# A change to a kernel

A Trainium2 kernel in Tile. Each change is traced through the code before it is run; then its result is given, and at the end why.

## The inputs

From the reference program:

~~~python
D_MODEL = 2048
BATCH = 1
SEQ = 256
DEPTH = 1
CHUNK = 64
Q_BLOCK = 128
N_MEM = 256
SB_HEADS = 8
SB_HEAD_DIM = 128
DSA_HEADS = 8
DSA_HEAD_DIM = 128
IDX_HEADS = 8
IDX_HEAD_DIM = 64
DSA_TOPK_MAX = 256
MEM_HEADS = 4
MEM_HEAD_DIM = 256
N_BRANCH = 3
SB_W = SB_HEADS * SB_HEAD_DIM
DSA_W = DSA_HEADS * DSA_HEAD_DIM
MEM_W = MEM_HEADS * MEM_HEAD_DIM
BRANCH_WIDTH = 1024
IDX_Q_W = IDX_HEADS * IDX_HEAD_DIM
GATE_W = N_BRANCH * D_MODEL
D_IN = 3 * SB_W + 3 * DSA_W + MEM_W + IDX_Q_W + IDX_HEAD_DIM + IDX_HEADS + GATE_W
D_FF = 5504
CONV_WIDTH = 3
ROPE_THETA = 10000.0
NORM_EPS = 1e-6
kernel_name = "hybrid_sb_dsa_mem_convffn_block"
_drawn_inputs = setup_inputs
def setup_inputs(seed: int = 0) -> dict:
    key = jax.random.key(seed)
    ks = jax.random.split(key, 20)
    f32 = jnp.float32
    nrm = lambda k, shape, s: jax.random.normal(k, shape, f32) * s
    gain = lambda k, shape: 1.0 + 0.02 * jax.random.normal(k, shape, f32)
    offset = jax.random.randint(ks[2], (BATCH, 1), 0, 64, dtype=jnp.int32) * CHUNK
    positions = offset + jnp.arange(SEQ, dtype=jnp.int32)[None, :]
    return {
        "x": nrm(ks[0], (BATCH, SEQ, D_MODEL), 1.0),
        "mem": nrm(ks[1], (BATCH, N_MEM, D_MODEL), 1.0),
        "positions": positions,
        "attn_norm": gain(ks[3], (DEPTH, D_MODEL)),
        "mem_norm": gain(ks[4], (DEPTH, D_MODEL)),
        "w_in": nrm(ks[5], (DEPTH, D_MODEL, D_IN), D_MODEL ** -0.5),
        "b_gate": nrm(ks[6], (DEPTH, GATE_W), 0.02),
        "dsa_q_norm": gain(ks[7], (DEPTH, DSA_HEAD_DIM)),
        "dsa_k_norm": gain(ks[8], (DEPTH, DSA_HEAD_DIM)),
        "mem_q_norm": gain(ks[9], (DEPTH, MEM_HEAD_DIM)),
        "mem_k_norm": gain(ks[10], (DEPTH, MEM_HEAD_DIM)),
        "w_mem_kv": nrm(ks[11], (DEPTH, D_MODEL, 2 * MEM_W), D_MODEL ** -0.5),
        "w_branch": nrm(ks[12], (DEPTH, N_BRANCH, BRANCH_WIDTH, D_MODEL), BRANCH_WIDTH ** -0.5),
        "w_out": nrm(ks[13], (DEPTH, D_MODEL, D_MODEL), D_MODEL ** -0.5),
        "ffn_norm": gain(ks[14], (DEPTH, D_MODEL)),
        "w_up": nrm(ks[15], (DEPTH, D_MODEL, 2 * D_FF), D_MODEL ** -0.5),
        "conv_w": nrm(ks[16], (DEPTH, CONV_WIDTH, 2 * D_FF), CONV_WIDTH ** -0.5),
        "conv_b": nrm(ks[17], (DEPTH, 2 * D_FF), 0.02),
        "w_down": nrm(ks[18], (DEPTH, D_FF, D_MODEL), D_FF ** -0.5),
    }
def setup_inputs(seed=0):
    import zlib
    import numpy as np
    out = dict(_drawn_inputs(seed))
    spreads = {}
    factors = {'attn_norm': 3.13,
     'mem_norm': 8.0,
     'b_gate': 8.0,
     'dsa_q_norm': 8.0,
     'dsa_k_norm': 8.0,
     'mem_q_norm': 8.0,
     'mem_k_norm': 8.0,
     'ffn_norm': 3.916,
     'conv_b': 4.083}
    for name, (base, spread) in spreads.items():
        noise = np.random.default_rng([zlib.crc32(name.encode()), seed]).standard_normal(out[name].shape)
        drawn = base * np.exp(spread * noise) if base else spread * noise
        out[name] = __import__('jax').numpy.asarray(drawn.astype(out[name].dtype))
    for name, factor in factors.items():
        out[name] = (out[name] * factor).astype(out[name].dtype)
    return out
~~~

## The kernel

This version passes the check below. Parts that the changes do not touch are left out, as marked.

~~~python
import math
from contextlib import ExitStack
import concourse.bass as bass
import concourse.tile as tile
from concourse import mybir
from concourse.masks import make_identity
from concourse._compat import with_exitstack
F32 = mybir.dt.float32
F32R = mybir.dt.float32r
BF16 = mybir.dt.bfloat16
I32 = mybir.dt.int32
AF = mybir.ActivationFunctionType
ALU = mybir.AluOpType
AX = mybir.AxisListType
P = 128
D = 2048
T = 256
M = 256
KD = D // P
# ... lines 20 to 26 stand in the diff
ATTN_G, MEM_G, FFN_G, B_GATE, CONV_W, CONV_B, MQ_G, MK_G, N_PRM = 0, 16, 32, 48, 96, 354, 440, 442, 444
TWO_PI = 2.0 * math.pi
C1 = 3217.0 / 512.0
C2 = round((TWO_PI - C1) * 2.0 ** 27) / 2.0 ** 27
# ... lines 31 to 41 stand in the diff
    wraw = ctx.enter_context(tc.tile_pool(name="wraw", bufs=4))
# ... lines 43 to 88 stand in the diff
    nc.scalar.dma_start(pos_i, pos)
    inv_sb = const.tile([P, 96], F32, name="inv_sb")
    nc.scalar.dma_start(inv_sb, bcast_rows(inv, 96))
    gqk_sb = const.tile([P, 2, P], F32, name="gqk_sb")
    nc.scalar.dma_start(gqk_sb, bcast_rows(gqk, 2 * P))
    ident = const.tile([P, P], F32, name="ident")
    make_identity(nc, ident)
    ident_bf = const.tile([P, P], BF16, name="ident_bf")
    nc.gpsimd.tensor_copy(ident_bf, ident)
    smask = const.tile([P, P], BF16, name="smask")
# ... lines 99 to 110 stand in the diff
    nc.vector.tensor_scalar_mul(hb, prm_sb[:, B_GATE:B_GATE + 48], 0.5)
    def rsqrt(pool, v, n):
        y = pool.tile([P, n], F32, name="rs_y")
        t = pool.tile([P, n], F32, name="rs_t")
        nc.vector.tensor_scalar(y.bitcast(I32), v.bitcast(I32), -0.5, 1597463007.0, op0=ALU.mult, op1=ALU.add)
        for _ in range(3):
            nc.vector.scalar_tensor_tensor(t, y, -0.5, v, op0=ALU.mult, op1=ALU.mult)
# ... lines 118 to 134 stand in the diff
        for tt in range(2):
            nc.tensor.transpose(pb[:, tt * P:(tt + 1) * P], r[:, tt:tt + 1].to_broadcast([P, P]), ident)
        o = pool.tile([P, T], F32, name=name)
# ... lines 138 to 164 stand in the diff
        mv = h8("mv").rearrange("p (m c) -> p m c", c=1024)
        def heads256(ps, g0, dst, b0, r=None, r2=None):
            for tt in range(2):
# ... lines 168 to 174 stand in the diff
                    nc.vector.tensor_scalar(v, ss, r2[:, tt:tt + 1], 1.0 / 256, op0=ALU.mult, op1=ALU.mult)
                    nc.vector.tensor_scalar_add(v, v, EPS)
                else:
                    nc.vector.tensor_scalar(v, ss, 1.0 / 256, EPS, op0=ALU.mult, op1=ALU.add)
                y = rsqrt(sp, v, 2)
                if r is not None:
# ... lines 181 to 187 stand in the diff
                    nc.tensor.transpose(pt[:, b * P:(b + 1) * P], nat[:, b * P:(b + 1) * P], ident)
                pv = pt.rearrange("p (h d t) -> p h d t", h=2, d=2)
# ... lines 190 to 215 stand in the diff
        def softmax_tail(e, seg, sums):
            r = sp.tile([P, 2], F32, name="rsum")
            nc.vector.reciprocal(r, sums)
            for tt, (a, b) in enumerate(seg):
                nc.vector.tensor_scalar(e[:, a:b], e[:, a:b], r[:, tt:tt + 1], None, op0=ALU.mult)
# ... lines 221 to 261 stand in the diff
        for tt in range(2):
            nc.vector.tensor_scalar(ang[:, tt * 96:(tt + 1) * 96], inv_sb, posf[:, tt:tt + 1], None, op0=ALU.mult)
        n_ = tp.tile([P, 192], F32, name="n_", bufs=1)
        nh = tp.tile([P, 192], F32, name="nh", bufs=1)
        nl = tp.tile([P, 192], F32, name="nl", bufs=1)
        nc.vector.tensor_scalar(n_, ang, 1.0 / TWO_PI, MAGIC, op0=ALU.mult, op1=ALU.add)
        nc.vector.tensor_scalar_add(n_, n_, -MAGIC)
# ... lines 269 to 271 left out
        for c_, m_ in ((C1, nh), (C1, nl), (C2, nh), (C2, nl), (C3, n_)):
            nc.vector.scalar_tensor_tensor(ang, m_, -c_, ang, op0=ALU.mult, op1=ALU.add)
        sh, ch, ab = nh, nl, n_
        nc.scalar.activation(sh, ang, AF.Sin, scale=0.5)
# ... lines 276 to 284 left out
        for i, nm in enumerate(("q", "k")):
            tb = tp.tile([P, 2, 4, 64], F32, name="tab_" + nm, bufs=1)
            for tt in range(2):
                g1, g2 = gqk_sb[:, i, 0:64], gqk_sb[:, i, 64:128]
                nc.vector.tensor_mul(tb[:, tt, 0, :], g1, cs[:, tt, 0:64])
                nc.vector.tensor_mul(tb[:, tt, 1, :], g2, sn[:, tt, 0:64])
                nc.vector.tensor_mul(tb[:, tt, 2, :], g2, cs[:, tt, 0:64])
# ... lines 292 to 298 stand in the diff
            def v(i):
                return tmp[:, i, :w].rearrange("p (h d) -> p h d", d=half)
            x1, x2 = src[:, :, 0:half], src[:, :, half:2 * half]
            nc.vector.tensor_mul(v(0), x1, b(c1))
            nc.vector.tensor_mul(v(1), x2, b(s2))
            nc.vector.tensor_mul(v(2), x2, b(c2))
# ... lines 305 to 332 stand in the diff
            nc.scalar.activation(kz[:, :, tt * P:(tt + 1) * P], pt[:, :256].rearrange("p (z t) -> p z t", t=P), AF.Copy)
        dq = h8("dqT").rearrange("p (h t) -> p h t", t=T)
        dk = h8("dkT").rearrange("p (h t) -> p h t", t=T)
# ... lines 336 to 347 stand in the diff
                    y = rsqrt(sp, v, 4)
# ... lines 349 to 355 stand in the diff
                    for h in range(4):
                        nc.tensor.transpose(pt[:, h * P:(h + 1) * P], nat[:, h * P:(h + 1) * P], ident)
# ... lines 358 to 366 stand in the diff
            sc = tp.tile([P, T], F32, name="sc", bufs=1)
            per = 512 // nk
            for g in range(8 // per):
                pl = pa.tile([P, 512], F32, name="s", bufs=2)
                for j in range(per):
                    h = g * per + j
                    mm(pl[:, j * nk:(j + 1) * nk], qiT[:, h // 2, tt * P:(tt + 1) * P], kz[:, h % 2, :nk], True, True)
# ... lines 374 to 385 left out
            for r in range(TOPK // 8):
                m8 = sp.tile([P, 8], F32, name="m8")
                nc.vector.max(out=m8, in_=cur[:, :nk])
                nxt = tp.tile([P, T], F32, name="cur")
                nc.vector.match_replace(out=nxt[:, :nk], in_to_replace=m8, in_values=cur[:, :nk], imm_value=-3.4e38)
                cur = nxt
# ... lines 392 to 398 stand in the diff
            mm(pS[:, 0:128], dq[:, h, 0:P], dk[:, h, 0:P], True, True)
            mm(pS[:, 128:384], dq[:, h, P:T], dk[:, h, :], True, True)
            e = tp.tile([P, 512], F32, name="e")[:, :384]
            nc.vector.scalar_tensor_tensor(e, pS[:, :384], P ** -0.5, sel, op0=ALU.mult, op1=ALU.add)
            mx = sp.tile([P, 2], F32, name="mx")
            for tt, (a, b) in enumerate(seg):
                nc.vector.reduce_max(mx[:, tt:tt + 1], e[:, a:b], axis=AX.X)
            nc.vector.tensor_scalar_mul(mx, mx, -1.0)
            sums = sp.tile([P, 2], F32, name="sums")
            for tt, (a, b) in enumerate(seg):
                nc.scalar.activation(e[:, a:b], e[:, a:b], AF.Exp, bias=mx[:, tt:tt + 1],
                                     accum_out=sums[:, tt:tt + 1])
            softmax_tail(e, seg, sums)
            pt = pa.tile([P, 512], F32, name="t")
            nc.tensor.transpose(pt[:, 0:128], e[:, 0:128], ident)
            nc.tensor.transpose(pt[:, 128:256], e[:, 128:256], ident)
            nc.tensor.transpose(pt[:, 256:384], e[:, 256:384], ident)
            pT = tp.tile([P, 512], F32, name="pT")
# ... lines 417 to 436 stand in the diff
            mm(pz[:, 256:384], sk[:, h, P:T], sq[:, h, P:T], False, False)
            mm(pz[:, 0:128], ident_bf, smask, False, False)
            mm(pz[:, 256:384], ident_bf, smask, False, True)
            az = tp.tile([P, 512], F32, name="e")[:, :384]
            nc.scalar.activation(az, pz[:, :384], AF.Abs)
            nc.scalar.activation(az, az, AF.Exp, scale=-1.0)
            nc.scalar.activation(az, az, AF.Ln, bias=1.0)
            nc.vector.scalar_tensor_tensor(az, pz[:, :384], 0.0, az, op0=ALU.max, op1=ALU.add)
            ah = tp.tile([P, 384], F32R, name="ah")
            al = tp.tile([P, 384], F32R, name="al")
            nc.scalar.activation(ah, az, AF.Copy)
            nc.vector.tensor_sub(al, az, ah.bitcast(F32))
            for i, a_ in enumerate((ah, al)):
                mm(pz[:, 0:256], tri[:, 0, :], a_[:, 0:256], False, False)
                mm(pz[:, 128:256], tri[:, 1, :], a_[:, 256:384], False, False)
                mm(pz[:, 256:384], tri[:, 0, :], a_[:, 256:384], False, i == 1)
            pT = tp.tile([P, 512], F32, name="pT")
# ... lines 454 to 501 stand in the diff
                x2.append(xr)
            for q in range(2):
                pt = pa.tile([P, 2, T], F32, name="t")
                for k in range(2):
                    for tt in range(2):
                        nc.tensor.transpose(pt[:, k, tt * P:(tt + 1) * P],
# ... lines 508 to 516 stand in the diff
        r2 = rsqrt(const, v, 2)
        r2b = bcast_cols(const, r2, "r2b")
# ... lines 519 to 539 stand in the diff
                                         bias=col(CONV_B + blk))
                    nc.vector.scalar_tensor_tensor(cv[:, b, :], u[:, b, 1:T + 1], col(CONV_W + 86 + blk), cv[:, b, :],
                                                   op0=ALU.mult, op1=ALU.add)
                    nc.vector.scalar_tensor_tensor(cv[:, b, :], u[:, b, 0:T], col(CONV_W + blk), cv[:, b, :],
                                                   op0=ALU.mult, op1=ALU.add)
                conv.append(cv)
# ... lines 546 to 564 stand in the diff
    import concourse.bacc as bacc
    from concourse.bass_utils import run_bass_kernel_spmd
    c = np.ascontiguousarray
    x, mem, positions = np.asarray(x)[0], np.asarray(mem)[0], np.asarray(positions)[0]
# ... lines 569 to 583 stand in the diff
            for n in _ORDER]
    out = nc.dram_tensor("out_0", (T, D), F32, kind="ExternalOutput").ap()
    with tile.TileContext(nc) as tc:
        hybrid_block(tc, *args, out)
    r = run_bass_kernel_spmd(nc, [{f"in_{n}": a for n, a in arrays.items()}], core_ids=[0])
    return r.results[0]["out_0"].reshape(1, T, D)
~~~

## The check

Each version is built for the chip and then run in the instruction-level simulator with its race detector on. The run must end, and the outputs must be finite and agree with the reference within bounds. A version can fail by a data race, a semaphore race, a deadlock, NaN or inf, wrong values, a read of memory that it has not written, or a refusal by the build. The simulator fills memory that was never written with NaN and refuses most reads of bytes that still belong to an earlier tile. Tile gives a tile its slot at its first write; tiles of one tag take their slots in the order in which the code first writes them, while other ready work may be reordered; a deadlock over slots is found when the kernel is built.

## Change 1, to the kernel above

~~~diff
--- before.py
+++ after.py
@@ -20,7 +20,6 @@
 DFF = 5504
 NFF = DFF // P
 EPS = 1e-6
-KT = 2
 TOPK = 64
 CHUNK = 64
 QA, KA, VA, QB, KB, VB, QM, QI, GL = 0, 1024, 2048, 3072, 4096, 5120, 6144, 7168, 7752
@@ -31,11 +30,36 @@
 C3 = TWO_PI - C1 - C2
 MAGIC = 12582912.0
 NEG = -1.0e30
+def weight_chunks():
+    for c in range(4):
+        yield "kv", KD, c * 512, 512
+    for base, n in ((QM, 1024), (QI, 512), (QI + 512, 72), (KB, 1024), (QB, 1024), (VB, 1024)):
+        for c in range(0, n, 512):
+            yield "in", KD, base + c, min(512, n - c)
+    for br in (2, 1, 0):
+        for c in range(0, D, 256):
+            yield "in", KD, GL + br * D + c, 256
+            yield "b%d" % br, D // 2 // P, c, 256
+        if br == 2:
+            for base, n in ((KA, 256), (QA, 256), (VA, 512)):
+                for c in range(0, 1024, n):
+                    yield "in", KD, base + c, n
+    for c in range(4):
+        yield "out", KD, c * 512, 512
+    for c in range(0, DFF, 256):
+        for half in range(2):
+            yield "up", KD, half * DFF + c, min(256, DFF - c)
+    for c in range(4):
+        yield "down", NFF, c * 512, 512
+def weight_tiles():
+    for name, nk, c0, n in weight_chunks():
+        kt = min(8, 1024 // n)
+        for j in range(0, nk, kt):
+            yield name, j, min(kt, nk - j), c0, n
 def bcast_rows(ap, n):
     return bass.AP(tensor=ap.tensor, offset=ap.offset, ap=[[0, P], [1, n]])
 @with_exitstack
-def hybrid_block(ctx: ExitStack, tc: tile.TileContext, x, xT, mem, memT, pos, inv, prm, gqk,
-                 w_in, w_mem_kv, w_branch, w_out, w_up, w_down, out):
+def hybrid_block(ctx: ExitStack, tc: tile.TileContext, x, xT, mem, memT, pos, inv, prm, gqk, wts, out):
     nc = tc.nc
     PSUM = bass.MemoryType.PSUM
     const = ctx.enter_context(tc.tile_pool(name="const", bufs=1))
@@ -43,46 +67,51 @@
     whl = ctx.enter_context(tc.tile_pool(name="whl", bufs=3))
     xp = ctx.enter_context(tc.tile_pool(name="xp", bufs=1))
     dram = ctx.enter_context(tc.tile_pool(name="dram", bufs=1, space=bass.MemoryType.DRAM))
-    pj = ctx.enter_context(tc.tile_pool(name="pj", bufs=4, space=PSUM))
+    pj = ctx.enter_context(tc.tile_pool(name="pj", bufs=2, space=PSUM))
     pa = ctx.enter_context(tc.tile_pool(name="pa", bufs=1, space=PSUM))
     def mm(o, l, r, start, stop):
         nc.tensor.matmul(o, l, r, start=start, stop=stop, skip_group_check=True)
-    def raw_tile():
-        return wraw.tile([P, KT, 512], F32, name="raw")
-    def w_tiles(w, nk, c0, n):
-        for j in range(0, nk, KT):
-            kn = min(KT, nk - j)
-            raw = raw_tile()
-            nc.sync.dma_start(raw[:, :kn, :n],
-                              w[j * P:(j + kn) * P, c0:c0 + n].rearrange("(k p) c -> p k c", p=P))
-            hi = whl.tile([P, KT, 512], F32R, name="whi")
-            lo = whl.tile([P, KT, 512], F32R, name="wlo")
+    tiles = enumerate(weight_tiles())
+    def w_tiles(name, nk, c0, n):
+        j = 0
+        while j < nk:
+            at, (name_, j_, kn, c0_, n_) = next(tiles)
+            assert (name_, j_, c0_, n_) == (name, j, c0, n), (name, j, c0, n)
+            raw = wraw.tile([P, 1024], F32, name="raw")
+            nc.sync.dma_start(raw[:, :kn * n], wts[at, :, :kn * n])
+            hi = whl.tile([P, 1024], F32R, name="whi")
+            lo = whl.tile([P, 1024], F32R, name="wlo")
             with tc.high_priority():
-                nc.scalar.activation(hi[:, :kn, :n], raw[:, :kn, :n], AF.Copy)
-                nc.vector.tensor_sub(lo[:, :kn, :n], raw[:, :kn, :n], hi[:, :kn, :n].bitcast(F32))
+                nc.scalar.activation(hi[:, :kn * n], raw[:, :kn * n], AF.Copy)
+                nc.vector.tensor_sub(lo[:, :kn * n], raw[:, :kn * n], hi[:, :kn * n].bitcast(F32))
             for k in range(kn):
-                yield j + k, hi[:, k, :n], lo[:, k, :n]
-    def proj_rows(ah, al, w, nk, c0, n):
-        ps = [pj.tile([P, 512], F32, name="pj") for _ in range(2)]
-        for kt, hi, lo in w_tiles(w, nk, c0, n):
+                yield j + k, hi[:, k * n:(k + 1) * n], lo[:, k * n:(k + 1) * n]
+            j += kn
+    def proj_rows(a, name, nk, c0, n):
+        ps = pj.tile([P, 2, 512], F32, name="pj")
+        for kt, hi, lo in w_tiles(name, nk, c0, n):
             for tt in range(2):
-                lh = ah(kt)[:, tt * P:(tt + 1) * P]
-                ll = al(kt)[:, tt * P:(tt + 1) * P]
-                mm(ps[tt][:, :n], lh, hi, kt == 0, False)
-                mm(ps[tt][:, :n], lh, lo, False, False)
-                mm(ps[tt][:, :n], ll, hi, False, kt == nk - 1)
+                d = ps[:, tt, :n]
+                lh, ll = (a[:, kt, i, tt * P:(tt + 1) * P] for i in range(2))
+                mm(d, lh, hi, kt == 0, False)
+                mm(d, lh, lo, False, False)
+                mm(d, ll, hi, False, kt == nk - 1)
         return ps
-    def proj_cols(ah, al, w, nk, c0, n):
-        nb = n // P
-        ps = [pj.tile([P, 2, T], F32, name="pj") for _ in range((nb + 1) // 2)]
-        for kt, hi, lo in w_tiles(w, nk, c0, n):
-            for b in range(nb):
-                d = ps[b // 2][:, b % 2, :]
+    def proj_cols(a, name, nk, c0, n):
+        ps = pj.tile([P, 2, 2, T], F32, name="pj")
+        for kt, hi, lo in w_tiles(name, nk, c0, n):
+            for b in range(n // P):
                 wh, wl = hi[:, b * P:(b + 1) * P], lo[:, b * P:(b + 1) * P]
-                mm(d, wh, ah(kt), kt == 0 and b % 2 == 0, False)
-                mm(d, wh, al(kt), False, False)
-                mm(d, wl, ah(kt), False, kt == nk - 1)
+                mm(ps[:, b], wh, a[:, kt], kt == 0, False)
+                mm(ps[:, b, 0, :], wl, a[:, kt, 0, :], False, kt == nk - 1)
         return ps
+    def split(dst, src, scale=1.0):
+        nc.scalar.activation(dst[..., 0, :], src, AF.Copy, scale=scale)
+        if isinstance(scale, float) and scale == 1.0:
+            nc.vector.tensor_sub(dst[..., 1, :], src, dst[..., 0, :].bitcast(F32))
+        else:
+            nc.vector.scalar_tensor_tensor(dst[..., 1, :], src, scale, dst[..., 0, :].bitcast(F32),
+                                           op0=ALU.mult, op1=ALU.subtract)
     prm_sb = const.tile([P, N_PRM], F32, name="prm_sb")
     nc.scalar.dma_start(prm_sb, prm)
     pos_i = const.tile([P, 2], I32, name="pos_i")
@@ -99,12 +128,6 @@
     nc.gpsimd.memset(smask, 0.0)
     nc.gpsimd.affine_select(out=smask, in_=smask, compare_op=ALU.is_gt, fill=NEG, base=0,
                             pattern=[[1, P]], channel_multiplier=-1)
-    tri_f = const.tile([P, 2, P], F32, name="tri_f")
-    nc.gpsimd.memset(tri_f, -1.0)
-    nc.gpsimd.affine_select(out=tri_f[:, 0, :], in_=tri_f[:, 0, :], compare_op=ALU.is_ge, fill=0.0, base=0,
-                            pattern=[[-1, P]], channel_multiplier=1)
-    tri = const.tile([P, 2, P], F32R, name="tri")
-    nc.vector.tensor_copy(tri, tri_f)
     def col(i):
         return prm_sb[:, i:i + 1]
     hb = const.tile([P, 48], F32, name="hb")
@@ -118,17 +141,14 @@
             nc.vector.tensor_mul(t, t, y)
             nc.vector.scalar_tensor_tensor(y, t, 1.5, y, op0=ALU.add, op1=ALU.mult)
         return y
-    def row_rstd(pool, src):
-        ss = pool.tile([P, 2, 2], F32, name="ss")
+    def row_rstd(pool, rows, src):
+        ss = pool.tile([P, 2], F32, name="ss")
         for tt in range(2):
-            for h in range(2):
-                nat = raw_tile().rearrange("p k c -> p (k c)")
-                nc.sync.dma_start(nat, src[tt * P:(tt + 1) * P, h * 1024:(h + 1) * 1024])
-                junk = pool.tile([P, 1024], BF16, name="junk")
-                nc.scalar.activation(junk, nat, AF.Square, accum_out=ss[:, tt, h:h + 1])
+            nat = rows.tile([P, D], F32, name="nat_rows", tag="h8")
+            nc.scalar.dma_start(nat, src[tt * P:(tt + 1) * P, :])
+            nc.scalar.activation(nat, nat, AF.Square, accum_out=ss[:, tt:tt + 1])
         v = pool.tile([P, 2], F32, name="msq")
-        nc.vector.tensor_add(v, ss[:, :, 0], ss[:, :, 1])
-        nc.vector.tensor_scalar(v, v, 1.0 / D, EPS, op0=ALU.mult, op1=ALU.add)
+        nc.vector.tensor_scalar(v, ss, 1.0 / D, EPS, op0=ALU.mult, op1=ALU.add)
         return rsqrt(pool, v, 2)
     def bcast_cols(pool, r, name):
         pb = pa.tile([P, 512], F32, name="t")
@@ -138,27 +158,31 @@
         nc.vector.tensor_copy(o, pb[:, :T])
         return o
     x2d = dram.tile([T, D], F32, name="x2d")
-    xh = xp.tile([P, KD, T], F32R, name="xh")
-    xl = xp.tile([P, KD, T], F32R, name="xl")
+    xc = xp.tile([P, KD, 2, T], F32R, name="xc")
     with ExitStack() as actx:
-        hp = actx.enter_context(tc.tile_pool(name="hp", bufs=8))
+        hp = actx.enter_context(tc.tile_pool(name="hp", bufs=6))
+        op = actx.enter_context(tc.tile_pool(name="op", bufs=2))
         sp = actx.enter_context(tc.tile_pool(name="sp", bufs=2))
         t5 = actx.enter_context(tc.tile_pool(name="t5", bufs=2))
+        tg = actx.enter_context(tc.tile_pool(name="tg", bufs=2))
+        tri_f = t5.tile([P, 512], F32, name="nat")[:, :256].rearrange("p (a b) -> p a b", b=P)
+        nc.gpsimd.memset(tri_f, -1.0)
+        nc.gpsimd.affine_select(out=tri_f[:, 0, :], in_=tri_f[:, 0, :], compare_op=ALU.is_ge, fill=0.0, base=0,
+                                pattern=[[-1, P]], channel_multiplier=1)
+        tri = const.tile([P, 2, P], F32R, name="tri")
+        nc.vector.tensor_copy(tri, tri_f)
         def h8(name):
             return hp.tile([P, 2048], F32, name=name, tag="h8")
         mctx = ExitStack()
         yp = mctx.enter_context(tc.tile_pool(name="yp", bufs=1))
-        mh = yp.tile([P, KD, M], F32R, name="mh")
-        ml = yp.tile([P, KD, M], F32R, name="ml")
-        for q in range(4):
-            piece = raw_tile().rearrange("p a b -> p (a b)").rearrange("p (k t) -> p k t", t=M)
-            nc.sync.dma_start(piece, memT[4 * q * P:4 * (q + 1) * P, :].rearrange("(k p) t -> p k t", p=P))
-            for k in range(4):
-                kt = 4 * q + k
-                nc.scalar.activation(mh[:, kt, :], piece[:, k, :], AF.Copy, scale=col(MEM_G + kt))
-                nc.vector.scalar_tensor_tensor(ml[:, kt, :], piece[:, k, :], col(MEM_G + kt),
-                                               mh[:, kt, :].bitcast(F32), op0=ALU.mult, op1=ALU.subtract)
-        rmem = row_rstd(yp, mem)
+        mc = yp.tile([P, KD, 2, M], F32R, name="mc")
+        mf = op.tile([P, KD, M], F32, name="mf", tag="oc")
+        pieces = ((0, 1), (1, 4), (4, 8), (8, 12), (12, 16))
+        for a, b in pieces:
+            nc.scalar.dma_start(mf[:, a:b, :], memT[a * P:b * P, :].rearrange("(k p) t -> p k t", p=P))
+        for kt in range(KD):
+            split(mc[:, kt], mf[:, kt, :], col(MEM_G + kt))
+        rmem = row_rstd(yp, hp, mem)
         rmem2 = yp.tile([P, 2], F32, name="rmem2")
         nc.vector.tensor_mul(rmem2, rmem, rmem)
         mkT = h8("mkT").rearrange("p (b t) -> p b t", t=M)
@@ -168,7 +192,7 @@
                 ss = sp.tile([P, 2], F32, name="ss2")
                 junk = t5.tile([P, 512], BF16, name="junk5")
                 for h in range(2):
-                    nc.scalar.activation(junk[:, h * 256:(h + 1) * 256], ps[tt][:, h * 256:(h + 1) * 256], AF.Square,
+                    nc.scalar.activation(junk[:, h * 256:(h + 1) * 256], ps[:, tt, h * 256:(h + 1) * 256], AF.Square,
                                          accum_out=ss[:, h:h + 1])
                 v = sp.tile([P, 2], F32, name="v2")
                 if r is not None:
@@ -181,7 +205,7 @@
                     nc.vector.tensor_scalar(y, y, r[:, tt:tt + 1], None, op0=ALU.mult)
                 nat = t5.tile([P, 512], F32, name="nat")
                 for h in range(2):
-                    nc.vector.tensor_scalar(nat[:, h * 256:(h + 1) * 256], ps[tt][:, h * 256:(h + 1) * 256],
+                    nc.vector.tensor_scalar(nat[:, h * 256:(h + 1) * 256], ps[:, tt, h * 256:(h + 1) * 256],
                                             y[:, h:h + 1], None, op0=ALU.mult)
                 pt = pa.tile([P, 512], F32, name="t")
                 for b in range(4):
@@ -190,26 +214,27 @@
                 for d in range(2):
                     nc.scalar.activation(dst[:, b0 + d:b0 + 4:2, tt * P:(tt + 1) * P], pv[:, :, d, :], AF.Copy,
                                          scale=col(g0 + d))
-        mhf, mlf = (lambda kt: mh[:, kt, :]), (lambda kt: ml[:, kt, :])
+        def normalize_x():
+            rx = row_rstd(sp, hp, x)
+            rxb = bcast_cols(yp, rx, "rxb")
+            xf = op.tile([P, KD, T], F32, name="xf", tag="oc")
+            for a, b in pieces[2:]:
+                a = 0 if a == 4 else a
+                nc.scalar.dma_start(xf[:, a:b, :], xT[a * P:b * P, :].rearrange("(k p) t -> p k t", p=P))
+            for kt in range(KD):
+                nc.vector.scalar_tensor_tensor(xf[:, kt, :], xf[:, kt, :], col(ATTN_G + kt), rxb,
+                                               op0=ALU.mult, op1=ALU.mult)
+            for q in range(4):
+                split(xc[:, 4 * q:4 * q + 4], xf[:, 4 * q:4 * q + 4, :])
         for c in range(2):
-            ps = proj_rows(mhf, mlf, w_mem_kv, KD, c * 512, 512)
+            ps = proj_rows(mc, "kv", KD, c * 512, 512)
+            if c == 0:
+                normalize_x()
             heads256(ps, MK_G, mkT, 4 * c, rmem, rmem2)
         for c in range(2):
-            ps = proj_rows(mhf, mlf, w_mem_kv, KD, 1024 + c * 512, 512)
+            ps = proj_rows(mc, "kv", KD, 1024 + c * 512, 512)
             for mt in range(2):
-                nc.scalar.activation(mv[:, mt, c * 512:(c + 1) * 512], ps[mt], AF.Copy, scale=rmem[:, mt:mt + 1])
-        rx = row_rstd(yp, x)
-        rxb = bcast_cols(yp, rx, "rxb")
-        for q in range(4):
-            piece = raw_tile().rearrange("p a b -> p (a b)").rearrange("p (k t) -> p k t", t=T)
-            nc.sync.dma_start(piece, xT[4 * q * P:4 * (q + 1) * P, :].rearrange("(k p) t -> p k t", p=P))
-            for k in range(4):
-                nc.vector.scalar_tensor_tensor(piece[:, k, :], piece[:, k, :], col(ATTN_G + 4 * q + k), rxb,
-                                               op0=ALU.mult, op1=ALU.mult)
-            s = slice(4 * q, 4 * q + 4)
-            nc.scalar.activation(xh[:, s, :], piece, AF.Copy)
-            nc.vector.tensor_sub(xl[:, s, :], piece, xh[:, s, :].bitcast(F32))
-        xhf, xlf = (lambda kt: xh[:, kt, :]), (lambda kt: xl[:, kt, :])
+                nc.scalar.activation(mv[:, mt, c * 512:(c + 1) * 512], ps[:, mt], AF.Copy, scale=rmem[:, mt:mt + 1])
         mctx.close()
         tctx = ExitStack()
         tp = tctx.enter_context(tc.tile_pool(name="tp", bufs=2))
@@ -221,41 +246,6 @@
         def weighted_values(o, pt, v_of):
             mm(o, v_of(0), pt[:, 0:T], True, False)
             mm(o[:, P:T], v_of(1), pt[:, T:T + P], False, True)
-        mqT = h8("mqT").rearrange("p (b t) -> p b t", t=T)
-        for c in range(2):
-            ps = proj_rows(xhf, xlf, w_in, KD, QM + c * 512, 512)
-            heads256(ps, MQ_G, mqT, 4 * c)
-        om = h8("om").rearrange("p (b t) -> p b t", t=T)
-        seg = ((0, 256), (256, 512))
-        scl = 256 ** -0.5
-        for h in range(4):
-            pS = pa.tile([P, 512], F32, name="s", bufs=2)
-            for tt, (a, b) in enumerate(seg):
-                for d in range(2):
-                    mm(pS[:, a:b], mqT[:, 2 * h + d, tt * P:(tt + 1) * P], mkT[:, 2 * h + d, :],
-                       tt == 0 and d == 0, d == 1)
-            mx = sp.tile([P, 2], F32, name="mx")
-            nc.vector.reduce_max(mx, pS.rearrange("p (a b) -> p a b", b=256), axis=AX.X)
-            nc.vector.tensor_scalar_mul(mx, mx, -scl)
-            e = tp.tile([P, 512], F32, name="e")
-            sums = sp.tile([P, 2], F32, name="sums")
-            for tt, (a, b) in enumerate(seg):
-                nc.scalar.activation(e[:, a:b], pS[:, a:b], AF.Exp, bias=mx[:, tt:tt + 1], scale=scl,
-                                     accum_out=sums[:, tt:tt + 1])
-            softmax_tail(e, seg, sums)
-            pt = pa.tile([P, 512], F32, name="t")
-            for mt in range(2):
-                for tt in range(2):
-                    nc.tensor.transpose(pt[:, mt * 256 + tt * P:mt * 256 + (tt + 1) * P],
-                                        e[:, tt * 256 + mt * P:tt * 256 + (mt + 1) * P], ident)
-            pT = tp.tile([P, 512], F32, name="pT")
-            nc.scalar.activation(pT, pt, AF.Copy)
-            for d in range(2):
-                po = pa.tile([P, T], F32, name="o")
-                for mt in range(2):
-                    mm(po, mv[:, mt, h * 256 + d * P:h * 256 + (d + 1) * P], pT[:, mt * 256:(mt + 1) * 256],
-                       mt == 0, mt == 1)
-                nc.vector.tensor_copy(om[:, 2 * h + d, :], po)
         posf = sp.tile([P, 2], F32, name="posf")
         nc.vector.tensor_copy(posf, pos_i)
         ang = tp.tile([P, 192], F32, name="ang", bufs=1)
@@ -292,7 +282,7 @@
                 nc.vector.tensor_mul(tb[:, tt, 3, :], g1, sn[:, tt, 0:64])
             tabs[nm] = tb
         def rope(dst, src, c1, s2, c2, s1, nh_, half):
-            tmp = tp.tile([P, 4, 256], F32, name="rt")
+            tmp = tp.tile([P, 4, 256], F32, name="rt", bufs=1)
             w = nh_ * half
             def b(t):
                 return t.unsqueeze(1).to_broadcast([P, nh_, half])
@@ -305,28 +295,88 @@
             nc.vector.tensor_mul(v(3), x1, b(s1))
             nc.vector.tensor_sub(dst[:, :, 0:half], v(0), v(1))
             nc.vector.tensor_add(dst[:, :, half:2 * half], v(2), v(3))
+        mqT = h8("mqT").rearrange("p (b t) -> p b t", t=T)
+        for c in range(2):
+            ps = proj_rows(xc, "in", KD, QM + c * 512, 512)
+            heads256(ps, MQ_G, mqT, 4 * c)
+        om = op.tile([P, 8, 2, T], F32R, name="om", tag="oc")
+        seg = ((0, 256), (256, 512))
+        scl = 256 ** -0.5
+        for h in range(4):
+            pS = pa.tile([P, 512], F32, name="s", bufs=2)
+            for tt, (a, b) in enumerate(seg):
+                for d in range(2):
+                    mm(pS[:, a:b], mqT[:, 2 * h + d, tt * P:(tt + 1) * P], mkT[:, 2 * h + d, :],
+                       tt == 0 and d == 0, d == 1)
+            mx = sp.tile([P, 2], F32, name="mx")
+            nc.vector.reduce_max(mx, pS.rearrange("p (a b) -> p a b", b=256), axis=AX.X)
+            nc.vector.tensor_scalar_mul(mx, mx, -scl)
+            e = tp.tile([P, 512], F32, name="e")
+            sums = sp.tile([P, 2], F32, name="sums")
+            for tt, (a, b) in enumerate(seg):
+                nc.scalar.activation(e[:, a:b], pS[:, a:b], AF.Exp, bias=mx[:, tt:tt + 1], scale=scl,
+                                     accum_out=sums[:, tt:tt + 1])
+            softmax_tail(e, seg, sums)
+            pt = pa.tile([P, 512], F32, name="t")
+            for mt in range(2):
+                for tt in range(2):
+                    nc.tensor.transpose(pt[:, mt * 256 + tt * P:mt * 256 + (tt + 1) * P],
+                                        e[:, tt * 256 + mt * P:tt * 256 + (mt + 1) * P], ident)
+            pT = tp.tile([P, 512], F32, name="pT")
+            nc.scalar.activation(pT, pt, AF.Copy)
+            for d in range(2):
+                po = pa.tile([P, T], F32, name="o")
+                for mt in range(2):
+                    mm(po, mv[:, mt, h * 256 + d * P:h * 256 + (d + 1) * P], pT[:, mt * 256:(mt + 1) * 256],
+                       mt == 0, mt == 1)
+                split(om[:, 2 * h + d], po)
+        acc = []
+        def merge(br, o, then=None):
+            first = not acc
+            if first:
+                acc.extend(h8("acc").rearrange("p (b t) -> p b t", t=T) for _ in range(2))
+            for c in range(8):
+                pg = proj_cols(xc, "in", KD, GL + br * D + c * 256, 256)
+                th = tg.tile([P, 2, T], F32, name="th")
+                nc.scalar.activation(th, pg[:, :, 1, :], AF.Copy)
+                nc.vector.tensor_add(th, pg[:, :, 0, :], th)
+                for b in range(2):
+                    i = br * 16 + c * 2 + b
+                    nc.scalar.activation(th[:, b, :], th[:, b, :], AF.Tanh, scale=0.5, bias=hb[:, i:i + 1])
+                pb = proj_cols(o, "b%d" % br, 8, c * 256, 256)
+                a_ = acc[c // 4][:, (c % 4) * 2:(c % 4) * 2 + 2, :]
+                t_ = tg.tile([P, 2, T], F32, name="pbr", bufs=2)
+                nc.scalar.activation(t_, pb[:, :, 1, :], AF.Copy)
+                nc.vector.tensor_add(t_, pb[:, :, 0, :], t_)
+                if first:
+                    nc.vector.scalar_tensor_tensor(a_, th, 1.0, t_, op0=ALU.add, op1=ALU.mult)
+                    continue
+                nc.vector.scalar_tensor_tensor(t_, th, 1.0, t_, op0=ALU.add, op1=ALU.mult)
+                nc.vector.tensor_add(a_, a_, t_)
+                if then is not None:
+                    then(slice(2 * c, 2 * c + 2), a_)
         qiT = hp.tile([P, 2048], F32, name="qiT", tag="h8").rearrange("p (b t) -> p b t", t=512)[:, :, :T]
         kz = tp.tile([P, 2, T], F32, name="kz", bufs=1)
         wsc = tp.tile([P, 2, 8], F32, name="wsc", bufs=1)
-        ps = proj_rows(xhf, xlf, w_in, KD, QI, 512)
+        ps = proj_rows(xc, "in", KD, QI, 512)
         for tt in range(2):
             c_, s_ = cs[:, tt, 64:96], sn[:, tt, 64:96]
             nat = t5.tile([P, 512], F32, name="nat")
-            rope(nat.rearrange("p (h d) -> p h d", d=64), ps[tt].rearrange("p (h d) -> p h d", d=64),
+            rope(nat.rearrange("p (h d) -> p h d", d=64), ps[:, tt].rearrange("p (h d) -> p h d", d=64),
                  c_, s_, c_, s_, 8, 32)
             pt = pa.tile([P, 512], F32, name="t")
             for b in range(4):
                 nc.tensor.transpose(pt[:, b * P:(b + 1) * P], nat[:, b * P:(b + 1) * P], ident)
             nc.scalar.activation(qiT[:, :, tt * P:(tt + 1) * P], pt.rearrange("p (b t) -> p b t", t=P), AF.Copy)
-        ps = proj_rows(xhf, xlf, w_in, KD, QI + 512, 72)
+        ps = proj_rows(xc, "in", KD, QI + 512, 72)
         for tt in range(2):
             c_, s_ = cs[:, tt, 64:96], sn[:, tt, 64:96]
             nat = t5.tile([P, 512], F32, name="nat")
             kn = nat[:, :256].rearrange("p (z d) -> p z d", d=P)
             nc.vector.memset(nat[:, :256], 0.0)
-            rope(kn[:, 0:1, 0:64], ps[tt][:, 0:64].unsqueeze(1), c_, s_, c_, s_, 1, 32)
+            rope(kn[:, 0:1, 0:64], ps[:, tt, 0:64].unsqueeze(1), c_, s_, c_, s_, 1, 32)
             nc.vector.tensor_copy(kn[:, 1, 64:128], kn[:, 0, 0:64])
-            nc.vector.tensor_scalar_mul(wsc[:, tt, :], ps[tt][:, 64:72], 8.0 ** -0.5 * 64.0 ** -0.5)
+            nc.vector.tensor_scalar_mul(wsc[:, tt, :], ps[:, tt, 64:72], 8.0 ** -0.5 * 64.0 ** -0.5)
             pt = pa.tile([P, 512], F32, name="t")
             for z in range(2):
                 nc.tensor.transpose(pt[:, z * P:(z + 1) * P], kn[:, z, :], ident)
@@ -336,12 +386,12 @@
         dv = h8("dv").rearrange("p (m c) -> p m c", c=1024)
         for nm, base, dst in (("k", KB, dk), ("q", QB, dq)):
             for c in range(2):
-                ps = proj_rows(xhf, xlf, w_in, KD, base + c * 512, 512)
+                ps = proj_rows(xc, "in", KD, base + c * 512, 512)
                 for tt in range(2):
                     ss = sp.tile([P, 4], F32, name="ss4")
                     junk = t5.tile([P, 512], BF16, name="junk5")
                     for h in range(4):
-                        nc.scalar.activation(junk[:, h * P:(h + 1) * P], ps[tt][:, h * P:(h + 1) * P], AF.Square,
+                        nc.scalar.activation(junk[:, h * P:(h + 1) * P], ps[:, tt, h * P:(h + 1) * P], AF.Square,
                                              accum_out=ss[:, h:h + 1])
                     v = sp.tile([P, 4], F32, name="v4")
                     nc.vector.tensor_scalar(v, ss, 1.0 / P, EPS, op0=ALU.mult, op1=ALU.add)
@@ -349,7 +399,7 @@
                     nat = t5.tile([P, 512], F32, name="nat")
                     nv = nat.rearrange("p (h d) -> p h d", d=P)
                     tb = tabs[nm]
-                    rope(nv, ps[tt].rearrange("p (h d) -> p h d", d=P),
+                    rope(nv, ps[:, tt].rearrange("p (h d) -> p h d", d=P),
                          tb[:, tt, 0, :], tb[:, tt, 1, :], tb[:, tt, 2, :], tb[:, tt, 3, :], 4, 64)
                     nc.vector.tensor_mul(nv, nv, y.unsqueeze(2).to_broadcast([P, 4, P]))
                     pt = pa.tile([P, 512], F32, name="t")
@@ -358,9 +408,9 @@
                     nc.scalar.activation(dst[:, 4 * c:4 * c + 4, tt * P:(tt + 1) * P],
                                          pt.rearrange("p (h t) -> p h t", t=P), AF.Copy)
         for c in range(2):
-            ps = proj_rows(xhf, xlf, w_in, KD, VB + c * 512, 512)
+            ps = proj_rows(xc, "in", KD, VB + c * 512, 512)
             for mt in range(2):
-                nc.scalar.activation(dv[:, mt, c * 512:(c + 1) * 512], ps[mt], AF.Copy)
+                nc.scalar.activation(dv[:, mt, c * 512:(c + 1) * 512], ps[:, mt], AF.Copy)
         sel = tp.tile([P, 384], F32, name="sel", bufs=1)
         for tt in range(2):
             nk = P * (tt + 1)
@@ -392,7 +442,7 @@
             s_ = sel[:, 0:128] if tt == 0 else sel[:, 128:384]
             nc.vector.tensor_tensor(s_, cur[:, :nk], sc[:, :nk], op=ALU.is_equal)
             nc.vector.tensor_scalar_mul(s_, s_, NEG)
-        od = h8("od").rearrange("p (h t) -> p h t", t=T)
+        od = op.tile([P, 8, 2, T], F32R, name="od", tag="oc")
         seg = ((0, 128), (128, 384))
         for h in range(8):
             pS = pa.tile([P, 512], F32, name="s", bufs=2)
@@ -417,20 +467,22 @@
             nc.scalar.activation(pT[:, :384], pt[:, :384], AF.Copy)
             po = pa.tile([P, T], F32, name="o")
             weighted_values(po, pT, lambda s: dv[:, s, h * P:(h + 1) * P])
-            nc.vector.tensor_copy(od[:, h, :], po)
+            split(od[:, h], po)
+        merge(2, om)
         sq = h8("sqT").rearrange("p (h t) -> p h t", t=T)
         sk = h8("skT").rearrange("p (h t) -> p h t", t=T)
         sv = h8("sv").rearrange("p (m c) -> p m c", c=1024)
         for base, dst, scl in ((KA, sk, 1.0), (QA, sq, P ** -0.5)):
-            for c in range(2):
-                ps = proj_cols(xhf, xlf, w_in, KD, base + c * 512, 512)
-                for b in range(2):
-                    nc.scalar.activation(dst[:, 4 * c + 2 * b:4 * c + 2 * b + 2, :], ps[b], AF.Copy, scale=scl)
+            for c in range(4):
+                ps = proj_cols(xc, "in", KD, base + c * 256, 256)
+                d = dst[:, 2 * c:2 * c + 2, :]
+                nc.scalar.activation(d, ps[:, :, 1, :], AF.Copy, scale=scl)
+                nc.vector.scalar_tensor_tensor(d, ps[:, :, 0, :], scl, d, op0=ALU.mult, op1=ALU.add)
         for c in range(2):
-            ps = proj_rows(xhf, xlf, w_in, KD, VA + c * 512, 512)
+            ps = proj_rows(xc, "in", KD, VA + c * 512, 512)
             for mt in range(2):
-                nc.scalar.activation(sv[:, mt, c * 512:(c + 1) * 512], ps[mt], AF.Copy)
-        osb = h8("osb").rearrange("p (h t) -> p h t", t=T)
+                nc.scalar.activation(sv[:, mt, c * 512:(c + 1) * 512], ps[:, mt], AF.Copy)
+        osb = op.tile([P, 8, 2, T], F32R, name="osb", tag="oc")
         for h in range(8):
             pz = pa.tile([P, 512], F32, name="s", bufs=2)
             mm(pz[:, 0:256], sk[:, h, 0:P], sq[:, h, :], True, False)
@@ -454,48 +506,21 @@
             nc.scalar.activation(pT[:, :384], pz[:, :384], AF.Exp)
             po = pa.tile([P, T], F32, name="o")
             weighted_values(po, pT, lambda s: sv[:, s, h * P:(h + 1) * P])
-            nc.vector.tensor_copy(osb[:, h, :], po)
-        acc = [h8("acc").rearrange("p (b t) -> p b t", t=T) for _ in range(2)]
+            split(osb[:, h], po)
+        merge(1, od)
         tctx.close()
         gp = actx.enter_context(tc.tile_pool(name="gp", bufs=1))
-        tp = actx.enter_context(tc.tile_pool(name="tg", bufs=2))
-        gh = gp.tile([P, KD, T], F32R, name="gh")
-        gl = gp.tile([P, KD, T], F32R, name="gl")
-        for i, (br, o) in enumerate(((2, om), (1, od), (0, osb))):
-            oh = hp.tile([P, 8, T], F32R, name="oh", tag="h8")
-            ol = hp.tile([P, 8, T], F32R, name="ol", tag="h8")
-            nc.scalar.activation(oh, o, AF.Copy)
-            nc.vector.tensor_sub(ol, o, oh.bitcast(F32))
-            for c in range(4):
-                pg = proj_cols(xhf, xlf, w_in, KD, GL + br * D + c * 512, 512)
-                th = tp.tile([P, 4, T], F32, name="th")
-                for b in range(4):
-                    nc.scalar.activation(th[:, b, :], pg[b // 2][:, b % 2, :], AF.Tanh, scale=0.5,
-                                         bias=hb[:, br * 16 + c * 4 + b:br * 16 + c * 4 + b + 1])
-                pb = proj_cols(lambda kt: oh[:, kt, :], lambda kt: ol[:, kt, :], w_branch[br], 8, c * 512, 512)
-                for q in range(2):
-                    a_ = acc[c // 2][:, (c % 2) * 4 + 2 * q:(c % 2) * 4 + 2 * q + 2, :]
-                    t_ = th[:, 2 * q:2 * q + 2, :]
-                    if i == 0:
-                        nc.vector.scalar_tensor_tensor(a_, t_, 1.0, pb[q], op0=ALU.add, op1=ALU.mult)
-                        continue
-                    nc.vector.scalar_tensor_tensor(t_, t_, 1.0, pb[q], op0=ALU.add, op1=ALU.mult)
-                    nc.vector.tensor_add(a_, a_, t_)
-                    if i == 2:
-                        s = slice(4 * c + 2 * q, 4 * c + 2 * q + 2)
-                        nc.scalar.activation(gh[:, s, :], a_, AF.Copy, scale=0.5)
-                        nc.vector.scalar_tensor_tensor(gl[:, s, :], a_, 0.5, gh[:, s, :].bitcast(F32),
-                                                       op0=ALU.mult, op1=ALU.subtract)
-        x2h = xp.tile([P, KD, T], F32R, name="x2h", tag="xh")
-        x2l = xp.tile([P, KD, T], F32R, name="x2l", tag="xl")
+        mg = gp.tile([P, KD, 2, T], F32R, name="mg")
+        merge(0, osb, lambda blocks, a_: split(mg[:, blocks], a_, 0.5))
+        x2c = xp.tile([P, KD, 2, T], F32R, name="x2c", tag="xc")
         ss = const.tile([P, 2, 4], F32, name="ssx2")
         for c in range(4):
-            ps = proj_rows(lambda kt: gh[:, kt, :], lambda kt: gl[:, kt, :], w_out, KD, c * 512, 512)
+            ps = proj_rows(mg, "out", KD, c * 512, 512)
             x2 = []
             for tt in range(2):
-                xr = tp.tile([P, 512], F32, name="xr", bufs=4)
+                xr = tg.tile([P, 512], F32, name="xr", tag=("th", "pbr")[tt])
                 nc.sync.dma_start(xr, x[tt * P:(tt + 1) * P, c * 512:(c + 1) * 512])
-                nc.vector.tensor_add(xr, xr, ps[tt])
+                nc.vector.tensor_add(xr, xr, ps[:, tt])
                 nc.sync.dma_start(x2d[tt * P:(tt + 1) * P, c * 512:(c + 1) * 512], xr)
                 junk = t5.tile([P, 512], BF16, name="junk5")
                 nc.scalar.activation(junk, xr, AF.Square, accum_out=ss[:, tt, c:c + 1])
@@ -508,9 +533,7 @@
                                             x2[tt][:, (2 * q + k) * P:(2 * q + k + 1) * P], ident)
                 for k in range(2):
                     kt = 4 * c + 2 * q + k
-                    nc.scalar.activation(x2h[:, kt, :], pt[:, k, :], AF.Copy, scale=col(FFN_G + kt))
-                    nc.vector.scalar_tensor_tensor(x2l[:, kt, :], pt[:, k, :], col(FFN_G + kt),
-                                                   x2h[:, kt, :].bitcast(F32), op0=ALU.mult, op1=ALU.subtract)
+                    split(x2c[:, kt], pt[:, k, :], col(FFN_G + kt))
         v = const.tile([P, 2], F32, name="vx2")
         nc.vector.reduce_sum(v, ss, axis=AX.X)
         nc.vector.tensor_scalar(v, v, 1.0 / D, EPS, op0=ALU.mult, op1=ALU.add)
@@ -519,21 +542,19 @@
     with ExitStack() as fctx:
         ap_ = fctx.enter_context(tc.tile_pool(name="ap", bufs=1))
         up = fctx.enter_context(tc.tile_pool(name="up", bufs=2))
-        fh = ap_.tile([P, NFF, T], F32R, name="fh")
-        fl = ap_.tile([P, NFF, T], F32R, name="fl")
-        x2hf, x2lf = (lambda kt: x2h[:, kt, :]), (lambda kt: x2l[:, kt, :])
-        for c0 in range(0, NFF, 4):
-            nb = min(4, NFF - c0)
+        fc = ap_.tile([P, NFF, 2, T], F32R, name="fc")
+        for c0 in range(0, NFF, 2):
+            nb = min(2, NFF - c0)
             conv = []
             for half in range(2):
-                ps = proj_cols(x2hf, x2lf, w_up, KD, half * DFF + c0 * P, nb * P)
-                u = up.tile([P, 4, T + 2], F32, name="u")
+                ps = proj_cols(x2c, "up", KD, half * DFF + c0 * P, nb * P)
+                u = up.tile([P, 2, T + 2], F32, name="u", bufs=3)
                 nc.gpsimd.memset(u[:, :, 0:2], 0.0)
-                for q in range((nb + 1) // 2):
-                    n = min(2, nb - 2 * q)
-                    nc.vector.tensor_mul(u[:, 2 * q:2 * q + n, 2:], ps[q][:, :n, :],
-                                         r2b.unsqueeze(1).to_broadcast([P, n, T]))
-                cv = up.tile([P, 4, T], F32, name="cv%d" % half)
+                uv = u[:, :nb, 2:]
+                nc.scalar.activation(uv, ps[:, :nb, 1, :], AF.Copy)
+                nc.vector.tensor_add(uv, ps[:, :nb, 0, :], uv)
+                nc.vector.tensor_mul(uv, uv, r2b.unsqueeze(1).to_broadcast([P, nb, T]))
+                cv = up.tile([P, 2, T], F32, name="cv%d" % half)
                 for b in range(nb):
                     blk = half * NFF + c0 + b
                     nc.scalar.activation(cv[:, b, :], u[:, b, 2:], AF.Identity, scale=col(CONV_W + 172 + blk),
@@ -546,19 +567,15 @@
             g_, v_ = conv[0][:, :nb, :], conv[1][:, :nb, :]
             nc.scalar.activation(g_, g_, AF.Silu)
             nc.vector.tensor_mul(v_, g_, v_)
-            s = slice(c0, c0 + nb)
-            nc.scalar.activation(fh[:, s, :], v_, AF.Copy)
-            nc.vector.tensor_sub(fl[:, s, :], v_, fh[:, s, :].bitcast(F32))
+            split(fc[:, c0:c0 + nb], v_)
         for c in range(4):
-            ps = proj_rows(lambda kt: fh[:, kt, :], lambda kt: fl[:, kt, :], w_down, NFF, c * 512, 512)
+            ps = proj_rows(fc, "down", NFF, c * 512, 512)
             for tt in range(2):
                 xr = up.tile([P, 512], F32, name="xr2")
                 nc.sync.dma_start(xr, x2d[tt * P:(tt + 1) * P, c * 512:(c + 1) * 512])
-                o = up.tile([P, 512], F32, name="o")
-                nc.vector.tensor_add(o, xr, ps[tt])
-                nc.sync.dma_start(out[tt * P:(tt + 1) * P, c * 512:(c + 1) * 512], o)
-_ORDER = ["x", "xT", "mem", "memT", "pos", "inv", "prm", "gqk", "w_in", "w_mem_kv", "w_branch", "w_out", "w_up",
-          "w_down"]
+                nc.vector.tensor_add(xr, xr, ps[:, tt])
+                nc.sync.dma_start(out[tt * P:(tt + 1) * P, c * 512:(c + 1) * 512], xr)
+_ORDER = ["x", "xT", "mem", "memT", "pos", "inv", "prm", "gqk", "wts"]
 def kernel(x, mem, positions, attn_norm, mem_norm, w_in, b_gate, dsa_q_norm, dsa_k_norm, mem_q_norm, mem_k_norm,
            w_mem_kv, w_branch, w_out, ffn_norm, w_up, conv_w, conv_b, w_down):
     import numpy as np
@@ -569,15 +586,22 @@
     rows = [attn_norm, mem_norm, ffn_norm, b_gate, conv_w, conv_b, mem_q_norm, mem_k_norm]
     prm = np.concatenate([np.asarray(a).reshape(-1, P) for a in rows], axis=0)
     half = lambda n: (10000.0 ** (-np.arange(n) / n)).astype(np.float32)
+    w_branch = np.asarray(w_branch)[0]
+    mats = {"in": np.asarray(w_in)[0], "kv": np.asarray(w_mem_kv)[0], "out": np.asarray(w_out)[0],
+            "up": np.asarray(w_up)[0], "down": np.asarray(w_down)[0], "b0": w_branch[0], "b1": w_branch[1],
+            "b2": w_branch[2]}
+    plan = list(weight_tiles())
+    wts = np.zeros((len(plan), P, 1024), mats["in"].dtype)
+    for at, (name, j, kn, c0, n) in enumerate(plan):
+        block = mats[name][j * P:(j + kn) * P, c0:c0 + n].reshape(kn, P, n)
+        wts[at, :, :kn * n] = block.transpose(1, 0, 2).reshape(P, kn * n)
     arrays = {
         "x": c(x), "xT": c(x.T), "mem": c(mem), "memT": c(mem.T),
         "pos": c(positions.reshape(2, P).T),
         "inv": c(np.concatenate([half(64), half(32)]).reshape(1, 96)),
         "prm": c(prm.T),
         "gqk": c(np.concatenate([np.asarray(dsa_q_norm), np.asarray(dsa_k_norm)], axis=0).reshape(1, 2 * P)),
-        "w_in": c(np.asarray(w_in)[0]), "w_mem_kv": c(np.asarray(w_mem_kv)[0]),
-        "w_branch": c(np.asarray(w_branch)[0]), "w_out": c(np.asarray(w_out)[0]),
-        "w_up": c(np.asarray(w_up)[0]), "w_down": c(np.asarray(w_down)[0]),
+        "wts": wts,
     }
     nc = bacc.Bacc("TRN2", target_bir_lowering=False, num_devices=1)
     args = [nc.dram_tensor(f"in_{n}", arrays[n].shape, mybir.dt.from_np(arrays[n].dtype), kind="ExternalInput").ap()
~~~

### Trace

1. The diff, hunk by hunk.
- `KT` goes. `weight_chunks`/`weight_tiles` add a global order of packed weight tiles, and `wts` replaces five DRAM inputs.
- `pj` drops to 2 bufs. Its tiles become `[P, 2, 512]` or `[P, 2, 2, T]`, 4096 B each.
- `w_tiles`, `proj_rows` and `proj_cols` are rewritten, and `split` is new. High and low parts sit together in `[.., 2, T]`.
- `tri_f` moves to `t5` tag `nat`. `row_rstd` takes rows from tag `h8`.
- `xc`, `mc`, `mf`, `xf` are new. `hp` goes 8 to 6 bufs; `op` (2) is new, and the pool `tg` (2) is opened earlier.
- `normalize_x` sits inside the first kv chunk. Memory attention moves after the rope tables; `rt` gets bufs=1.
- `merge` runs after each attention. `om`, `od`, `osb` move to tag `oc`.
- `mg`, `x2c`, `fc` replace pairs. `xr` uses tags `th`/`pbr`. The FFN takes two blocks at a time. The host packs `wts`.

2. Does each consumer meet its own tile in `tiles`? The kv plan is c0 = 0, 512, 1024, 1536, and the code does 0, 512, then 1024, 1536. Next come QM (2), QI, QI+512 with 72, then KB, QB, VB two each; the trace order agrees, because memory attention, though moved, still precedes QI. In `merge(2)` there are eight pairs `in` at GL+2D+256c, then `b2` with nk 8 = `D // 2 // P`. Then KA and QA at 256 four times each, VA at 512 twice, and br 1, br 0, `out`. For `up`, c0 runs 0, 2, .., 42, giving columns 0, 256, .., 5376; the last n is 128 in both. Any disagreement would trip the `assert`.

3. Do kn*n and the k offset fit? n=512 gives kt=2 and 1024 columns; n=256 gives 4; n=128 gives 8; n=72 gives min(8, 14)=8 and 576. `down` has nk=43: j=0, 2, .., 42, the last with kn=1. The host writes `block.transpose(1, 0, 2).reshape(P, kn * n)`, so column k*n+i is row (j+k)*P+p, and the kernel slices `hi[:, k * n:(k + 1) * n]`. The DMA fills exactly the `:kn * n` that the split reads, so no unwritten byte is read.

4. PSUM banks: `pj` is 2 tiles of 2 banks, 4. `pa` is `t` 1, `s` 2, `o` 1, again 4. Eight in all, exactly what exists.

5. Accumulation in `proj_cols`. `ps[:, b]` is 512 fp32, bank b of the tile. At kt=0, `mm(ps[:, b], wh, a[:, kt], True, False)` clears that bank's bits and writes all 512 columns; then `wl` adds into columns 0..255. Does b=1's start clear b=0's sum? They are different banks, and the Trainium skill's PSUM page confines the zero region to the one bank. At kt=7 or 15 both only add. Half 0 holds wh·ah+wl·ah and half 1 wh·al, and every consumer adds the two: `th`, `t_`, `d`, `uv`. Half 1 never sees stop, but last_mm has no effect on the sum and `mm` sets `skip_group_check=True`. In `proj_rows`, tt is the bank, with one start at kt=0 for each.

6. Operand legality. `tensor_add(th, pg[:, :, 0, :], th)` has one PSUM input. `scalar_tensor_tensor(d, ps[...], scl, d)` has one. `split(om[..], po)` reads `po` plus SBUF `dst`. `split(x2c[:, kt], pt[:, k, :], col(..))` has one PSUM tensor and an SBUF scalar. All writes by these engines go to SBUF. Moving operands are at most 512 columns. GpSimd touches only SBUF.

7. Tag `oc`, two slots. First writes: `mf`, `xf`, `om`, `od`, `osb`. `om` needs `mf` released; its last reads are the `mc` splits, which wait on nothing later. `od` needs `xf`, last read by the `xc` splits. `osb` needs `om`, last read in `merge(2, om)`, which is traced before `osb` is written and needs only `xc`, weights and `acc`. No cycle.

8. Tag `h8`, six slots. Two mem rows, two x rows, `mkT`, `mv` fill six; the rows release after their Square. Then `mqT`, `qiT`, `dk`, `dq` take four. `dv` is the seventh beside `mkT`, `mv`, `mqT`, and waits on memory attention, which needs nothing from `dv`. During `merge(2)`, `acc` twice plus at most `qiT`, `dq`, `dk`, `dv` is six. Then `sk`, `sq`, `sv` with `acc` is five. It closes.

9. Other slots. `rmem` is the sole `rs_y` in `yp`. `rx` is `rs_y` in `sp` and is consumed at once by `bcast_cols`. `rxb` is in `yp`, used before `mctx.close()`. `xr` per c takes one `th` and one `pbr`, two slots each, released by the Square, the transposes and the store. `u` uses two of three. `nat` for `tri_f` is released by the copy to `tri`.

10. Coverage of `normalize_x`: `pieces[2:]` is (4,8), (8,12), (12,16), and `a = 0 if a == 4` makes the first 0..8. All sixteen blocks are written before the multiply. `xc` is filled by q=0..3.

11. SBUF in bytes, memory phase. const: 1792+32+384+1024+512+256+256+192+1024+1024+128 = 6624. wraw 16384, whl 24576, xp 32768: 80352. hp 49152, op 32768: 162272. sp about 832, t5 6144, tg 8192: 177440. yp: 32768+1024+160 = 33952, giving 211392. The limit is about 212,800, so it fits with about 1,400 left. The gate phase is 177440+32768 = 210208. The FFN is 80352+88064+6240+8192+4096 = 186944.

12. The `tp` phase has about 35,400 B. Printed tags: ang, n_, nh, nl 3072; tables 4096; rt 4096; e 4096; pT 4096; kz 2048; wsc 64; sel 1536; sc 1024; cur 4096 at most if padded generously, 2048 by shape; ah and al 6144. By shape that is 32320, leaving about 3,100. `cs` and `sn` (768 each if separate) and any tile of the index scoring stand in left-out lines, so this total cannot be finished. The printed lines fit.

13. Values. `i = br * 16 + c * 2 + b` and `acc[c // 4][:, (c % 4) * 2:..]` both name block 2c+b. `then(slice(2 * c, 2 * c + 2), a_)` writes `mg` with 0.5. The first `merge` writes `acc` without reading it. For nb=1 the FFN uses `uv = u[:, :nb, 2:]` and conv reads b=0 only. `x2c` takes `xc`'s slot after `merge(0)`'s last gate read, which Tile orders. In-place `xr` is stored after its add, by a tracked dependency.

14. Weighing. No printed line yields a fault. The riskiest new access is the two-bank `pj` tile with its halves summed later, closed by `mm(ps[:, b], wh, a[:, kt], kt == 0, False)` covering all 512 columns first. The remaining doubt is SBUF space in the `tp` phase, from unseen tiles. The forecast is a pass.

Verdict before the run: it passes the check (chance of passing: 80 in 100).

### Result

The version passed the check.

## Why change 1 passed

A near version deadlocked:

~~~text
DeadlockException: Deadlock detected!
Tile rs_y_340 (needed by I-342, InstTensorScalarPtr from kernel.py::138) is waiting for a slot of tag 'rs_y' (without tag= or offset=, a tile's tag is its name) of pool 'yp' (bufs=1); all of that tag's slots are held by rs_y_170.
Tile nat_610 (needed by I-611, InstTensorScalarPtr from kernel.py::208) is waiting for a slot of tag 'nat' (without tag= or offset=, a tile's tag is its name) of pool 't5' (bufs=2); all of that tag's slots are held by nat_405, nat_435.
[cut]
~~~

From that version to this one:

~~~diff
--- before.py
+++ after.py
@@ -216,5 +216,5 @@
                                          scale=col(g0 + d))
         def normalize_x():
-            rx = row_rstd(yp, hp, x)
+            rx = row_rstd(sp, hp, x)
             rxb = bcast_cols(yp, rx, "rxb")
             xf = op.tile([P, KD, T], F32, name="xf", tag="oc")
~~~

The riskiest place is `normalize_x()`, now called between the first `proj_rows(mc, "kv", ...)` and `heads256(ps, MK_G, mkT, 4 * c, rmem, rmem2)`. `rmem` is the `rs_y` tile of `yp` (bufs=1) and is read until the last `mv` activation. `rx = row_rstd(sp, hp, x)` draws its `rs_y` from `sp` (bufs=2), so it need not wait for `rmem`.

The near version used `yp`. In its message `rs_y_340` (rx) waits for the slot held by `rs_y_170` (rmem). The rest of the cycle is likely this. `bcast_cols` writes its tag `t` tile before those of `heads256`, but needs rx. The transposes of `nat_405` and `nat_435` need later `t` tiles, so both `nat` slots stay held and `nat_610` waits. `mkT` gets its first write from those transposes, and `mv`, of the same tag `h8`, may not be first written before it, so the `mv` activations, `rmem`'s last readers, never run.

The deciding rule is that tiles of one tag are first written in code order, and a slot is free only after its readers. In the old kernel `row_rstd(yp, x)` stood after every reader of `rmem`, which protected it there. A deadlock found in the build reaches no chip.

The trace in hindsight. The forecast was right. Step 9 decides it with "`rx` is `rs_y` in `sp`", but never says that `rmem` is still to be read at that point, nor follows tag `t`; step 14 ranks the `pj` halves as riskiest instead.

False: step 1, "replaces five DRAM inputs": six go, `w_in`, `w_mem_kv`, `w_branch`, `w_out`, `w_up`, `w_down`. Also step 1, "`merge` runs after each attention": none follows the memory attention directly; `merge(2, om)` comes after the `od` loop, and `merge(1, od)` and `merge(0, osb)` both come after the `osb` loop. Step 7, `merge(2, om)` "needs only `xc`, weights and `acc`": it also reads `om` and `hb` and takes `pj` and `tg` slots. Step 12's "cur 4096 at most" is only a loose bound: two slots of 1024 B are 2048, already multiples of 32, and the total there uses 2048.

Step 12 rested on left-out lines. The pass settles that the `tp` phase fits and that no slot cycle exists in this build; it settles nothing about a chip.

To carry over. When a helper that allocates from a caller's pool is moved before the last reader of its earlier result, check that the second call does not need the bufs=1 slot that result still holds, and follow shared tags such as `t` whose first writes keep code order.
